# A change to a kernel

A Trainium2 kernel in raw Bass. Each change is traced through the code before it is run; then its result is given, and at the end why.

## The inputs

From the reference program:

~~~python
D_MODEL = 2048
BATCH = 1
SEQ = 256
DEPTH = 1
CHUNK = 64
EPS = 1e-6
MIX_WIDTH = D_MODEL
SSD_HEAD_DIM = 64
SSD_INNER = MIX_WIDTH // 2
SSD_HEADS = SSD_INNER // SSD_HEAD_DIM
SSD_GROUPS = 2
SSD_STATE = 128
SSD_CONV = 4
SSD_CONV_DIM = SSD_INNER + 2 * SSD_GROUPS * SSD_STATE
FOX_HEAD_DIM = 64
FOX_INNER = MIX_WIDTH - SSD_INNER
FOX_HEADS = FOX_INNER // FOX_HEAD_DIM
Q_BLOCK = 128
PEER_HEADS = 8
PEER_N_KEYS = 128
PEER_N_EXPERTS = PEER_N_KEYS * PEER_N_KEYS
PEER_KEY_DIM = 256
PEER_TOPK = 16
PEER_TOKEN_BLOCK = 128
IN_SPLITS = (SSD_INNER, SSD_CONV_DIM, SSD_HEADS, FOX_INNER, FOX_INNER, FOX_INNER, FOX_HEADS)
IN_PROJ_DIM = sum(IN_SPLITS)
N_MEM = 256
HEAD_DIM = 128
N_ATTN_HEADS = 8
ATTN_WIDTH = N_ATTN_HEADS * HEAD_DIM
CONV_CH = D_MODEL // 2
MIX_WIDTH_2 = ATTN_WIDTH + CONV_CH
IN_WIDTH = 3 * ATTN_WIDTH + 2 * CONV_CH
CONV_K = 31
MOBA_BLOCK = 256
MOBA_TOPK = 3
Q_CHUNK = 64
N_BUCKETS = 32
MAX_DISTANCE = 2048
N_CROSS_HEADS = 4
CROSS_HEAD_DIM = 128
def setup_inputs(seed=0):
    out = dict(first_inputs(seed))
    for name, value in second_inputs(seed + 1).items():
        if name != "x":
            out[name + "_2"] = value
    return out
def setup_inputs(seed=0):
    import zlib
    import numpy as np
    out = dict(_drawn_inputs(seed))
    spreads = {}
    factors = {'g_mix_2': 5.426,
     'conv_b_2': 3.152,
     'conv_ln_g_2': 5.822,
     'conv_ln_b_2': 6.466,
     'g_cross_2': 8.0,
     'g_mem_2': 8.0,
     'g_mlp_2': 9.465,
     'g_final_2': 7.911}
    for name, (base, spread) in spreads.items():
        noise = np.random.default_rng([zlib.crc32(name.encode()), seed]).standard_normal(out[name].shape)
        drawn = base * np.exp(spread * noise) if base else spread * noise
        out[name] = __import__('jax').numpy.asarray(drawn.astype(out[name].dtype))
    for name, factor in factors.items():
        out[name] = (out[name] * factor).astype(out[name].dtype)
    return out
~~~

## The kernel

This version passes the check below. Parts that the changes do not touch are left out, as marked.

~~~python
import numpy as np
import concourse.bass as bass
from concourse import mybir
from concourse.alu_op_type import AluOpType as ALU
from contextlib import ExitStack
F32 = mybir.dt.float32
F32R = mybir.dt.float32r
U32 = mybir.dt.uint32
ACT = mybir.ActivationFunctionType
AX = mybir.AxisListType
P = 128
D = 2048
T = 256
TT = T // P
KT = D // P
# ... lines 16 to 22 left out
PEER_HEADS, PEER_KEYS, TOPK = 8, 128, 16
PICKS = PEER_HEADS * TOPK
TBLOCK, TBLOCKS = 32, T // 32
# ... lines 26 to 38 left out
UNIT0, ROUND0 = {}, {}
_u = _g = 0
for _name, _kind, _n in STREAM:
    UNIT0[_name], ROUND0[_name] = _u, _g
# ... lines 43 to 60 left out
class Steps:
    def __init__(self, eng, sem):
        self.eng, self.sem, self.n, self.loops = eng, sem, 0, []
    def did(self, inst):
        inst.then_inc(self.sem, 1)
        self.n += 1
    def wait(self):
        self.eng.wait_ge(self.sem, lin(self.n, *((var, per) for var, per, _ in self.loops)))
    def do(self, inst):
        self.did(inst)
        self.wait()
    def enter(self, var, per):
        self.loops.append((var, per, self.n))
    def leave(self, times):
        _, per, first = self.loops.pop()
        assert self.n - first == per, (self.n - first, per)
        self.n = first + per * times
def lin(const, *terms):
    value = None
    for var, factor in terms:
        if var is None or factor == 0:
            continue
        term = var * factor if factor != 1 else var
        value = term if value is None else value + term
    return const if value is None else value + const
def build(nc, x_in, mem_in, stream, cols_in, consts_in, rows_in, wide_in, wdtf_in, keys_in,
          rel_in, onehot_in, out):
    ctx = ExitStack()
    with ctx:
# ... lines 90 to 107 left out
        a2 = [sb("a2_hi", [P, KT, T], F32R), sb("a2_lo", [P, KT, T], F32R)]
# ... lines 109 to 144 left out
        act0 = at("act0", [P, KT, T], F32, work_at)
# ... lines 146 to 150 left out
        gbuf = at("gbuf", [P, 4, TBLOCKS, 4 * TBLOCK], F32, work_at + 16384)
        pk = work_at + 32768
        top_v = [at(f"top_v{tt}", [P, 16, TOPK], F32, o) for tt, o in enumerate((pk, wdtf_at))]
        top_i = [at(f"top_i{tt}", [P, 16, TOPK], U32, o + 1024) for tt, o in enumerate((pk, wdtf_at))]
        top_f = at("top_f", [P, 16, TOPK], F32, pk + 2048)
        sc = at("sc", [P, TT, PEER_HEADS, TOPK], F32, pk + 3072)
        pos = [at(f"pos{tt}", [P, PEER_HEADS, TOPK], U32, pk + o) for tt, o in enumerate((4096, 12928))]
# ... lines 158 to 166 left out
        stage = at("stage", [P, 2, PEER_KEYS, TBLOCK], F32, a2_at)
# ... lines 168 to 201 left out
        a2_ready = sem("a2_ready")
# ... lines 203 to 246 left out
        g_write = [sem(f"g_write{i}") for i in range(2)]
        g_early = sem("g_early")
        g_full = sem("g_full")
        g_used = sem("g_used")
# ... lines 251 to 276 left out
        gates_d = nc.dram_tensor("gates_scratch", (TBLOCKS, P, PEER_KEYS * TBLOCK), F32, kind="Internal").ap()
        rel_d = nc.dram_tensor("rel_scratch", (ATTN_HEADS, 512), F32, kind="Internal").ap()
        NORMS = ["ln1", "ln2", "gmem", "lnf", "gmix", "gcross", "gmlp", "final"]
        NQ = {n: i for i, n in enumerate(NORMS)}
        BUILDS = ["ln1", "ln2"] + [f"u{r}" for r in range(1, PEER_ROUNDS)] + ["gmem", "gmix", "gcross", "gmlp"]
        BUILDS += [f"up{r}" for r in range(FF_ROUNDS)]
        BQ = {n: 16 * i for i, n in enumerate(BUILDS)}
        TRQ = {n: 16 * i for i, n in enumerate(n for n in BUILDS if n[0] != "u")}
        BUILT = {n: a2 if n == "gmix" else a1 for n in NORMS}
# ... lines 286 to 291 left out
        FOX = dict(CAUSAL, name="fox", heads=FOX_HEADS, d=64, masked=True, p=fox_p, slots=4, t=fox_t, t_slots=2,
                   s_banks=[4], o_banks=[7, 5], heads_out=2, dst=a2, kt=Z_TILES)
        MOBA = dict(CAUSAL, name="moba", heads=ATTN_HEADS, d=P, masked=True, p=moba_p, slots=3, t=moba_t, t_slots=8,
                    s_banks=[4], o_banks=[7, 4], heads_out=1, dst=a1, kt=0)
        CROSS = dict(FULL, name="cross", heads=CROSS_HEADS, d=P, masked=False, p=cross_p, slots=2, t=cross_t, t_slots=2,
                     s_banks=[4, 5], o_banks=[7], heads_out=1, dst=a2, kt=0)
# ... lines 298 to 317 left out
        def _(sp_eng):
# ... lines 319 to 323 left out
            with eng.Fori(1, UNITS // RAW) as g:
                for j in range(RAW):
                    eng.wait_ge(split_done, g * RAW + (j - RAW + 1))
                    eng.dma_start(raw[:, j, :], stream[bass.ds(g * RAW + j, 1), :, :].rearrange("a p n -> p (a n)"))\
                        .then_inc(raw_full[j], 16)
            for tt in range(TT):
                eng.wait_ge(fin, tt + 1)
                eng.dma_start(out[tt * P:(tt + 1) * P, :], x[:, tt, :]).then_inc(s_out, 16)
            eng.wait_ge(s_out, 32)
        @block.gpsimd
        def _(pool):
            eng = nc.gpsimd
            own = Steps(eng, pool_own)
            eng.dma_start(consts[:, :], consts_in).then_inc(s_small, 16)
            eng.dma_start(cols[:, :], cols_in).then_inc(s_small, 16)
            eng.dma_start(rows[:, :], rows_in.partition_broadcast(P)).then_inc(s_small, 16)
            eng.dma_start(wdtf[:, :, :], wdtf_in).then_inc(s_small, 16)
            own.do(eng.memset(stat[:, 12:14], -0.5))
            def rsqrt(name):
                eng.wait_ge(sq_done, TT * (NQ[name] + 1))
                own.do(eng.tensor_scalar(stat[:, 4:6], stat[:, 0:2], 1.0 / D, EPS, ALU.mult, ALU.add))
                eng.tensor_tensor(stat[:, 2:4], stat[:, 4:6], stat[:, 12:14], ALU.pow).then_inc(rs_done, 1)
            rsqrt("ln1")
            rsqrt("ln2")
            eng.wait_ge(mm_done, UNIT0["wq"])
            eng.dma_start(keys[:, :, :], keys_in).then_inc(s_keys, 16)
            def load_gates(r, g):
# ... lines 351 to 367 stand in the diff
            with eng.Fori(1, PEER_ROUNDS) as r:
                with eng.Fori(0, 4) as g:
                    eng.wait_ge(g_used, lin(4 - 16, (r, 16), (g, 4)))
                    load_gates(r, g)
                    eng.wait_ge(g_full, lin(16, (r, 64), (g, 16)))
            eng.dma_start(mem[:, :, :], mem_in.rearrange("(t p) d -> p t d", p=P)).then_inc(s_mem, 16)
            eng.wait_ge(g_used, 16 * PEER_ROUNDS)
            eng.dma_start(wide[:, :], wide_in[0:1, :].partition_broadcast(P)).then_inc(s_wide, 16)
            rsqrt("gmem")
            rsqrt("lnf")
            rsqrt("gmix")
            eng.wait_ge(mm_done, UNIT0["vg"] + 1)
            eng.dma_start(rel_sb[:, :], rel_in).then_inc(s_rel, 16)
            eng.dma_start(oneh_sb[:, :], onehot_in).then_inc(s_rel, 16)
            eng.wait_ge(relT_done, 1)
            eng.dma_start(rel_d[:, 0:REL], relT[:, 0:REL]).then_inc(s_relw, 16)
            eng.wait_ge(s_relw, 16)
            hankel = bass.AP(tensor=rel_d.tensor, offset=0, ap=[[1, P], [512, ATTN_HEADS], [1, T]])
            eng.dma_start(brev[:, :, :], hankel).then_inc(s_brev, 16)
            rsqrt("gcross")
            rsqrt("gmlp")
            eng.wait_ge(mm_done, UNIT0["up0"] + 1)
            eng.dma_start(wide[:, :], wide_in[1:2, :].partition_broadcast(P)).then_inc(s_wide, 16)
            rsqrt("final")
        @block.scalar
        def _(act):
            eng = nc.scalar
            own = Steps(eng, act_own)
            def hi(landed, k):
                eng.wait_ge(raw_full[k % RAW], landed)
                eng.activation(w_hi[k % SPLIT][:, :], raw[:, k % RAW, :], ACT.Copy).then_inc(hi_done, 1)
            def ahead(u, *loops):
                k = u + 2
                eng.wait_ge(mm_done, lin(u + 1, *loops))
                hi(lin(16 * (k // RAW + 1), *((v, n * 16 // RAW) for v, n in loops)), k)
            def feature(name, n, first, evict, r=None, unroll=False):
                u0 = UNIT0[name] + first
                if unroll:
                    for k in range(n):
                        eng.wait_ge(mm_done, lin(u0 + k + 1, (r, RU)))
                        if k == 0:
                            ahead(u0 + k, (r, RU))
                        evict(k // 4, k % 4)
                        if k > 0:
                            ahead(u0 + k, (r, RU))
                    return
                with eng.Fori(0, n // 4) as g:
                    for j in range(4):
                        eng.wait_ge(mm_done, lin(u0 + j + 1, (r, RU), (g, 4)))
                        evict(g, j)
                        ahead(u0 + j, (r, RU), (g, 4))
            def row_units(name, pairs, evict=None, last=False, r=None, skip=0):
                u0 = UNIT0[name] + 8 * skip
                loops = pairs - 1 if last else pairs
                with eng.Fori(0, loops) as g:
                    for j in range(8):
                        ahead(u0 + j, (r, RU), (g, 8))
                        if evict and j % 4 == 3:
                            evict(g, j // 4)
                if last:
                    for j in range(6):
                        ahead(u0 + 8 * loops + j)
            def square(name, src, tt):
                junk = junk_early if name in ("ln1", "ln2", "gmem") else junk_late
                eng.activation(junk[:, :], src[:, tt, :], ACT.Square, accum_out=stat[:, tt:tt + 1]).then_inc(sq_done, 1)
                eng.wait_ge(sq_done, TT * NQ[name] + tt + 1)
            def squares(name, src):
                for tt in range(TT):
                    square(name, src, tt)
            def scaled_tile(name, kt):
                eng.wait_ge(tr_done, TRQ[name] + kt + 1)
                eng.activation(BUILT[name][0][:, kt, :], bank[4 + kt % 4][:, 0:T], ACT.Copy, scale=col(name, kt))\
# ... lines 440 to 443 left out
            def head_exp(a, i):
                h = HEAD0[a["name"]] + i
                eng.wait_ge(at_max, h + 1)
                for q, (c, n) in enumerate(a["segs"]):
                    dst = a["p"][:, i % a["slots"], c:c + n]
                    src = dst if a["masked"] else bank[a["s_banks"][i % 2]][:, c:c + n]
                    eng.activation(dst, src, ACT.Exp, bias=amax[:, i % 4, q:q + 1],
                                   accum_out=asum[:, i % 4, q:q + 1]).then_inc(at_exp, 1)
            def head_copy(a, i):
# ... lines 453 to 456 left out
                eng.activation(a["t"][:, i % a["t_slots"], 0:a["width"]], bank[6][:, 0:a["width"]], ACT.Copy).then_inc(at_tc, 1)
# ... lines 458 to 462 left out
            eng.sem_inc(bank_free, 4)
# ... lines 464 to 466 left out
            eng.activation(wd[0][:, :, :], wdtf[:, :, :], ACT.Copy).then_inc(wd_done, 1)
            scaled_tiles("ln1")
            eng.wait_ge(s_sp, 1)
            eng.activation(dtf[:, :], bank[6][0:32, 0:T], ACT.Copy).then_inc(dtf_done, 1)
# ... lines 471 to 475 left out
            feature("xbc", 12, 0, lambda g, j: eng.activation(
                inT[:, bass.ds(g * 4 + j, 1), :].rearrange("p a t -> p (a t)"), bank[j][:, 0:T], ACT.Copy)
                .then_inc(bank_free, 1))
            def mix_unit(s):
                u = UNIT0["v1"] + s
                eng.wait_ge(mm_done, u + 1)
                if s < 8:
                    if s % 4 == 3:
                        for tt in range(TT):
                            eng.activation(v1[:, tt, (s // 4) * 512:(s // 4) * 512 + 512], bank[2 * (s // 4) + tt][:, :],
                                           ACT.Copy).then_inc(bank_free, 1)
                elif s < 16:
                    eng.activation(inT[:, 4 + s, :], bank[s % 4][:, 0:T], ACT.Silu).then_inc(bank_free, 1)
                elif s < 32:
                    eng.activation(inT[:, 4 + s, :], bank[s % 4][:, 0:T], ACT.Copy, scale=64 ** -0.5 if s % 2 == 0 else 1.0)\
                        .then_inc(bank_free, 1)
                ahead(u)
# ... lines 493 to 518 left out
            for j in range(6, 8):
                ahead(UNIT0["out1"] + j)
            row_units("out1", 1, skip=1)
# ... lines 522 to 524 left out
            for s in range(WQ_STEPS):
                if s in KEYS_AT:
                    h = KEYS_AT[s]
                    eng.wait_ge(sk_done, h + 1)
                    for tt in range(TT):
                        eng.activation(s_sb[tt][:, 2 * h:2 * h + 2, :], bank[4 + h % 4][:, tt * T:tt * T + T]
                                       .rearrange("p (a n) -> p a n", a=2), ACT.Copy).then_inc(sk_copied, 1)
                if s < 16:
                    eng.wait_ge(mm_done, UNIT0["wq"] + s + 1)
                    eng.activation(qT[:, s, :], bank[s % 4][:, 0:T], ACT.Copy).then_inc(bank_free, 1)
                    ahead(UNIT0["wq"] + s)
            def gelu0(g, j):
                eng.activation(act0[:, bass.ds(g * 4 + j, 1), :].rearrange("p a t -> p (a t)"),
                               bank[j][:, 0:T], ACT.Gelu).then_inc(bank_free, 1)
            feature("u0", 16, 0, gelu0, unroll=True)
            for tt in range(TT):
                eng.wait_ge(sm_dve, tt + 1)
                eng.activation(sc[:, tt, :, :], sc[:, tt, :, :], ACT.Exp).then_inc(sm_act, 1)
            for i in range(2):
                eng.sem_inc(g_write[i], 16)
            eng.sem_inc(g_evict, 2)
            with eng.Fori(0, TBLOCKS // 2) as pair:
                for half in range(2):
                    eng.wait_ge(g_write[half], lin(16, (pair, 16)))
                    with eng.Fori(0, TBLOCK // 8) as b:
                        for k in range(2):
                            eng.wait_ge(g_mm, lin(8 + half * TBLOCK + 4 * k + 4, (pair, 2 * TBLOCK), (b, 8)))
                            eng.activation(stage[:, half, :, bass.ds(lin(4 * k, (b, 8)), 4)].rearrange("p n t -> p t n"),
                                           bank[4 + k][:, :].rearrange("p (t n) -> p t n", t=4), ACT.Copy)\
                                .then_inc(g_evict, 1)
# ... lines 555 to 560 stand in the diff
                    eng.wait_ge(tmp_split, lin(BQ["u1"] + j - 3, (r, RT), (g, 4)))
                    eng.activation(tmp[:, j, :], bank[j][:, 0:T], ACT.Gelu).then_inc(tmp_full, 1)
                    eng.wait_ge(tmp_full, lin(BQ["u1"] + j + 1, (r, RT), (g, 4)))
                    eng.sem_inc(bank_free, 1)
                return evict
            with eng.Fori(0, PEER_ROUNDS - 2) as r:
                feature("u1", 16, 0, gelu(r), r, unroll=True)
                row_units("e1", 2, r=r)
            feature("u7", 16, 0, gelu(PEER_ROUNDS - 2), unroll=True)
            for j in range(16):
                if j in (1, 2):
                    eng.wait_ge(s_mem, 16)
                    square("gmem", mem, j - 1)
                if 5 <= j < 13:
                    scaled_tile("gmem", 2 * (j - 5))
                    scaled_tile("gmem", 2 * (j - 5) + 1)
                ahead(UNIT0["e7"] + j)
            eng.wait_ge(resid, 4)
            squares("lnf", x)
            for j in range(8):
                if j == 2:
                    eng.wait_ge(resid, 6)
                    squares("gmix", x)
# ... lines 584 to 587 left out
                if j < 4:
                    eng.activation(ckT[:, j, :], bank[j][:, 0:T], ACT.Copy).then_inc(bank_free, 1)
                ahead(UNIT0["ck"] + j)
            for tt in range(TT):
                eng.activation(cv[:, tt, :], bank[tt][:, :], ACT.Copy).then_inc(bank_free, 1 + 2 * tt)
            def mix2_unit(s):
# ... lines 594 to 596 left out
                if s < 16 and s % 2 == 0:
                    eng.activation(val[:, i, :], bank[s % 4][:, 0:T], ACT.Copy).then_inc(bank_free, 1)
# ... lines 599 to 602 left out
                elif s < 32 and s % 2 == 0:
                    eng.activation(q2[:, i, :], bank[s % 4][:, 0:T], ACT.Copy, scale=128 ** -0.5).then_inc(bank_free, 1)
                elif s < 32:
                    eng.activation(k2[:, i, :], bank[s % 4][:, 0:T], ACT.Copy).then_inc(bank_free, 1)
                elif s in (35, 39):
# ... lines 608 to 610 left out
                    for tt in range(TT):
                        eng.activation(v2[:, tt, c * 512:c * 512 + 512], bank[2 * c + tt][:, :], ACT.Copy)\
                            .then_inc(bank_free, 1)
                ahead(u)
            for s in range(MIX2_STEPS):
                if s == 5:
                    eng.wait_ge(s_relT, 1)
                    eng.activation(relT[:, 0:REL], bank[5][0:ATTN_HEADS, 0:REL], ACT.Copy).then_inc(relT_done, 1)
# ... lines 619 to 635 left out
                for n in (4, 5):
                    for i in range(4 * (n - 4), 4 * (n - 4) + 4) if s == LN_AT + n else ():
                        eng.wait_ge(cn_silu, i + 1)
                        eng.activation(a1[0][:, ATTN_HEADS + i, :], conv[:, i, :], ACT.Copy).then_inc(cn_hi, 1)
                mix2_unit(s)
            row_units("out2", 1, skip=1)
# ... lines 642 to 644 left out
            for s in range(CROSS_STEPS):
# ... lines 646 to 649 left out
                if s < CROSS_HEADS:
                    eng.wait_ge(mm_done, UNIT0["cq"] + s + 1)
                    eng.activation(cqT[:, s, :], bank[s][:, 0:T], ACT.Copy, scale=128 ** -0.5).then_inc(bank_free, 1)
                    ahead(UNIT0["cq"] + s)
            for j in range(4):
                ahead(UNIT0["co"] + j)
# ... lines 656 to 658 left out
            def relu(r, n0):
                def evict(g, j):
# ... lines 661 to 663 left out
                    eng.sem_inc(bank_free, 1)
                return evict
            with eng.Fori(0, FF_ROUNDS - 1) as r:
                feature("up0", 16, 0, relu(r, BQ["up0"]), r)
                row_units("down0", 2, r=r)
            feature(f"up{FF_ROUNDS - 1}", 16, 0, relu(None, BQ[f"up{FF_ROUNDS - 1}"]))
            row_units(f"down{FF_ROUNDS - 1}", 2, last=True)
# ... lines 671 to 673 left out
        def _(dve):
            eng = nc.vector
            own = Steps(eng, dve_own)
            def lo(done, k):
                eng.wait_ge(hi_done, done)
                eng.tensor_tensor(w_lo[k % SPLIT][:, :], raw[:, k % RAW, :], w_hi[k % SPLIT][:, :].bitcast(F32),
                                  ALU.subtract).then_inc(split_done, 1)
            def ahead(u, *loops):
                lo(lin(u + 3, *loops), u + 2)
            def split(dst, kt, src, sig, ap=None):
                h = dst[0][:, kt, :] if ap is None else dst[0][:, ap, :].rearrange("p a t -> p (a t)")
                l = dst[1][:, kt, :] if ap is None else dst[1][:, ap, :].rearrange("p a t -> p (a t)")
                own.do(eng.tensor_copy(h, src))
                eng.tensor_tensor(l, src, h.bitcast(F32), ALU.subtract).then_inc(sig, 1)
            def scaled_lo(name, kt):
                dst = BUILT[name]
                eng.wait_ge(tmp_full, BQ[name] + kt + 1)
                eng.scalar_tensor_tensor(dst[1][:, kt, :], bank[4 + kt % 4][:, 0:T], col(name, kt),
                                         dst[0][:, kt, :].bitcast(F32), ALU.mult, ALU.subtract).then_inc(tmp_split, 1)
# ... lines 693 to 695 left out
            def feature(name, n, first=0, extra=None, steps=0, r=None):
                u0 = UNIT0[name] + first
                with eng.Fori(0, n // 4) as g:
                    own.enter(g, steps)
                    for j in range(4):
                        if j == 0:
                            ahead(u0 + j, (r, RU), (g, 4))
                        if extra:
                            extra(g, j)
                        if j > 0:
                            ahead(u0 + j, (r, RU), (g, 4))
                    own.leave(n // 4)
            def add_chunk(c, pair, done):
                eng.wait_ge(mm_done, done)
                for tt in range(TT):
                    xs = x[:, tt, bass.ds(c, 512)]
                    eng.tensor_tensor(xs, bank[2 * pair + tt][:, :], xs, ALU.add).then_inc(bank_free, 1)
            def row_units(name, pairs, add=True, last=False, r=None, skip=0):
                u0 = UNIT0[name] + 8 * skip
                loops = pairs - 1 if last else pairs
                with eng.Fori(0, loops) as g:
                    for j in range(8):
                        if add and j % 4 == 3:
                            add_chunk(lin((j // 4) * 512 + 1024 * skip, (g, 1024)), j // 4, lin(u0 + j + 1, (r, RU), (g, 8)))
                        ahead(u0 + j, (r, RU), (g, 8))
                if last:
                    for j in range(8):
                        if j < 6:
                            ahead(u0 + 8 * loops + j)
                        if j % 4 == 3:
                            add_chunk(loops * 1024 + (j // 4) * 512, j // 4, u0 + 8 * loops + j + 1)
# ... lines 727 to 729 left out
            def normalise(name, src, dst, wide_n=None):
# ... lines 731 to 733 left out
                for tt in range(TT):
                    if wide_n:
                        i = eng.scalar_tensor_tensor(dst[:, tt, :], src[:, tt, :], stat[:, 2 + tt:3 + tt], wide[:, :],
                                                     ALU.mult, ALU.mult)
                    else:
                        i = eng.tensor_scalar(dst[:, tt, :], src[:, tt, :], stat[:, 2 + tt:3 + tt], None, ALU.mult)
                    i.then_inc(fin if name == "final" else (resid if name == "lnf" else normed), 1)
            def head_max(a, i):
# ... lines 742 to 746 left out
                for q, (c, n) in enumerate(a["segs"]):
                    m = amax[:, i % 4, q:q + 1]
                    if a["masked"]:
                        own.did(eng.tensor_tensor_reduce(a["p"][:, slot, c:c + n], b[:, c:c + n], C("mask", 2 * P - n),
                                                         1.0, NEG, ALU.add, ALU.max, m))
                    else:
                        own.did(eng.tensor_reduce(m, b[:, c:c + n], AX.X, ALU.max))
                own.wait()
                eng.tensor_scalar(amax[:, i % 4, :], amax[:, i % 4, :], -1.0, None, ALU.mult).then_inc(at_max, 1)
            def head_norm(a, i):
# ... lines 757 to 759 left out
                for q, (c, n) in enumerate(a["segs"]):
                    eng.tensor_scalar(a["p"][:, slot, c:c + n], a["p"][:, slot, c:c + n], asum[:, i % 4, q:q + 1],
                                      None, ALU.mult).then_inc(at_p, 1)
            def out_split(a, k):
                eng.wait_ge(at_o, HEAD0[a["name"]] + (k + 1) * a["heads_out"])
                split(a["dst"], a["kt"] + k, bank[a["o_banks"][k % len(a["o_banks"])]][:, 0:T], at_oc)
# ... lines 766 to 769 left out
            eng.tensor_tensor(wd[1][:, :, :], wdtf[:, :, :], wd[0][:, :, :].bitcast(F32), ALU.subtract).then_inc(wd_done, 1)
            scaled_los("ln1")
            eng.wait_ge(s_sp, 2)
            for tt in range(TT):
                own.did(eng.tensor_tensor(sp[:, 0, tt, :], bank[7][:, 32 * tt:32 * tt + 32], rows[:, 0:32], ALU.add))
            own.wait()
            own.do(eng.tensor_scalar(sp[:, 0, :, 16:32], sp[:, 0, :, 16:32], -1.0, None, ALU.mult))
            eng.scalar_tensor_tensor(sp[:, 2, :, :], sp[:, 0, :, :], -1.0, sp[:, 0, :, :], ALU.mult, ALU.min).then_inc(sp_dve, 1)
# ... lines 778 to 781 left out
            own.did(eng.tensor_scalar(sp[:, 5, :, :], sp[:, 4, :, :], 1e-30, None, ALU.max))
            own.wait()
            own.do(eng.reciprocal(sp[:, 5, :, :], sp[:, 5, :, :]))
            own.do(eng.tensor_tensor(sp[:, 5, :, :], sp[:, 5, :, :], sp[:, 1, :, :], ALU.mult))
            eng.wait_ge(sp_act, 3)
            own.do(eng.tensor_tensor(sp[:, 5, :, :], sp[:, 5, :, :], sp[:, 3, :, :], ALU.mult))
            own.do(eng.scalar_tensor_tensor(sp[:, 4, :, :], sp[:, 4, :, :], 0.0, sp[:, 1, :, :], ALU.is_equal, ALU.mult))
            own.do(eng.tensor_tensor(sp[:, 5, :, :], sp[:, 5, :, :], sp[:, 4, :, :], ALU.add))
            own.do(eng.scalar_tensor_tensor(sp[:, 0, :, :], sp[:, 0, :, :], 0.0, sp[:, 5, :, :], ALU.max, ALU.add))
            own.did(eng.tensor_scalar(sp[:, 1, :, 16:32], sp[:, 0, :, 16:32], -1.0, None, ALU.mult))
            for tt in range(TT):
                own.did(eng.scalar_tensor_tensor(sp[:, 1, tt, 0:16], sp[:, 0, tt, 0:16], -1.0, rows[:, 32:48],
                                                 ALU.mult, ALU.mult))
            own.wait()
            eng.memset(stat[:, 10:11], 0.0).then_inc(sp_dve, 1)
            feature("xbc", 12)
            def cumulative():
                eng.wait_ge(s_cum, 1)
                for tt in range(TT):
                    own.did(eng.tensor_scalar(acum[:, tt, :], bank[7][:, 16 * tt:16 * tt + 16], -1.0, None, ALU.mult))
                own.wait()
                own.do(eng.tensor_tensor(acum[:, 2, :], bank[7][:, 32:48], acum[:, 0, :], ALU.add))
                eng.memset(stat[:, 11:12], 0.0).then_inc(cum_dve, 1)
            def convolve(n):
# ... lines 806 to 811 left out
                own.do(eng.tensor_scalar(t, inT[:, i, :], w[3], None, ALU.mult))
                for d in (1, 2, 3):
                    inst = eng.scalar_tensor_tensor(t[:, d:T], inT[:, i, 0:T - d], w[3 - d], t[:, d:T], ALU.mult, ALU.add)
# ... lines 815 to 818 left out
            def masked_cb():
                for g in range(2):
                    eng.wait_ge(cb_done, g + 1)
                    own.did(eng.tensor_tensor(cbm[:, g, 0:T], bank[4 + g][:, 0:T], C("tri", 0, T), ALU.mult))
                    own.did(eng.tensor_tensor(cbm[:, g, T:T + P], bank[4 + g][:, T:T + P], C("tri"), ALU.mult))
                own.wait()
                eng.memset(stat[:, 11:12], 0.0).then_inc(cbm_done, 1)
            def values_dt(n):
                half, tt = n // 2, n % 2
                eng.wait_ge(xs_done, n + 1)
                eng.tensor_tensor(xdt[:, tt, half * 512:half * 512 + 512].rearrange("p (h c) -> p h c", c=64),
                                  bank[6 + n % 2][:, :].rearrange("p (h c) -> p h c", c=64),
                                  sp[:, 0, tt, half * 8:half * 8 + 8].unsqueeze(2).to_broadcast([P, 8, 64]),
                                  ALU.mult).then_inc(xdt_done, 1)
            def segments(h):
# ... lines 834 to 837 left out
                for k, (dst, src, bias) in enumerate([(0, 0, 0), (P, P, 2), (T, P, 1)]):
                    eng.tensor_scalar(seg[:, h % 2, dst:dst + P], b[:, c + src:c + src + P], acum[:, bias, h:h + 1], 0.0,
                                      ALU.add, ALU.min).then_inc(seg_raw, 1)
                eng.wait_ge(seg_raw, 3 * (h + 1))
                eng.sem_inc(seg_done, 1)
            def decay(h):
# ... lines 844 to 846 left out
                eng.tensor_tensor(seg_m[:, h % 6, :], seg[:, h % 2, :], cbm[:, h // 8, :], ALU.mult).then_inc(m_done, 1)
            def gated_y(i):
                eng.wait_ge(y_done, 2 * i + 2)
                own.do(eng.scalar_tensor_tensor(inT[:, i, :], inT[:, i, :], col("dskip", i), bank[6 + i % 2][:, 0:T],
                                                ALU.mult, ALU.add))
                eng.tensor_tensor(inT[:, i, :], inT[:, i, :], inT[:, XBC_TILES + i, :], ALU.mult).then_inc(y_out, 1)
            for s in range(MIX_STEPS):
# ... lines 854 to 874 left out
                if s in (19, 23):
                    g = (s - 19) // 4
                    eng.wait_ge(ms_done, 4 * (g + 1))
                    eng.tensor_scalar(rms[:, g, :], bank[5][:, 0:T], 1.0 / 512, EPS, ALU.mult, ALU.add).then_inc(rv_done, 1)
# ... lines 879 to 881 left out
                if 25 <= s < 29:
                    for i in (2 * (s - 25), 2 * (s - 25) + 1):
                        own.do(eng.scalar_tensor_tensor(inT[:, i, :], inT[:, i, :], col("nw1", i), rms[:, i // 4, :],
                                                        ALU.mult, ALU.mult))
                        split(a2, i, inT[:, i, :], a2_ready)
# ... lines 887 to 893 left out
                ahead(UNIT0["v1"] + s)
            for j in range(6, 8):
                add_chunk((j - 6) * 512, j - 6, UNIT0["out1"] + j + 1)
                ahead(UNIT0["out1"] + j)
            row_units("out1", 1, skip=1)
# ... lines 899 to 901 left out
            def best8(k, jobs):
                ks = slice(8 * k, 8 * k + 8)
                for src, v, i in jobs:
                    own.did(eng.max(v[:, ks], src))
                own.wait()
                for src, v, i in jobs:
                    own.did(eng.max_index(i[:, ks], v[:, ks], src))
                own.wait()
                if k == 0:
                    for src, v, i in jobs:
                        own.did(eng.match_replace(src, v[:, ks], src, NEG))
                    own.wait()
# ... lines 914 to 918 left out
            def sums(h):
                for tt in range(TT):
                    a, b = top_v[tt][:, 2 * h, :], top_v[tt][:, 2 * h + 1, :]
                    own.did(eng.tensor_tensor(cand[:, h % 2, tt, :].rearrange("p (a b) -> p a b", a=TOPK),
                                              a.unsqueeze(2).to_broadcast([P, TOPK, TOPK]),
                                              b.unsqueeze(1).to_broadcast([P, TOPK, TOPK]), ALU.add))
                own.wait()
            waiting = [UNIT0["u0"] + j for j in range(16)]
            def fill():
                ahead(waiting.pop(0))
            for s in range(2 * PEER_HEADS + 6):
# ... lines 930 to 938 left out
                if s < 16:
                    ahead(UNIT0["wq"] + s)
                else:
                    fill()
            for tt in range(TT):
                own.did(eng.tensor_copy(top_f[:, :, :], top_i[tt][:, :, :]))
                tf = top_f[:, :, :].rearrange("p (h two) k -> p h two k", two=2)
                own.did(eng.tensor_copy(first[:, :], sc[:, tt, :, 0]))
                pf = pos[tt][:, :, :].rearrange("p h k -> p (h k)")
                own.did(eng.tensor_scalar(posab[:, 0, :], pf, 4, None, ALU.logical_shift_right))
                own.did(eng.tensor_scalar(posab[:, 1, :], pf, 15, None, ALU.bitwise_and))
                own.wait()
                eng.tensor_tensor(sc[:, tt, :, :], sc[:, tt, :, :],
                                  first[:, :].unsqueeze(2).to_broadcast([P, PEER_HEADS, TOPK]),
                                  ALU.subtract).then_inc(sm_dve, 1)
                own.do(eng.tensor_copy(posf[:, :, :], posab[:, :, :]))
                for half in range(2):
                    if waiting:
                        fill()
                    own.do(eng.tensor_tensor(onehot[:, :, :], C("iota", 0, TOPK).unsqueeze(1).to_broadcast([P, PICKS, TOPK]),
                                             posf[:, half, :].unsqueeze(2).to_broadcast([P, PICKS, TOPK]), ALU.is_equal))
                    oh = onehot[:, :, :].rearrange("p (h k) a -> p h k a", h=PEER_HEADS)
                    own.do(eng.tensor_tensor(oh, oh, tf[:, :, half, :].unsqueeze(2).to_broadcast([P, PEER_HEADS, TOPK, TOPK]),
                                             ALU.mult))
                    if waiting:
                        fill()
                    own.do(eng.tensor_reduce(picked[:, tt, half, :], onehot[:, :, :], AX.X, ALU.add))
            while waiting:
                fill()
            for tt in range(TT):
                eng.wait_ge(sm_act, tt + 1)
                own.do(eng.tensor_reduce(gsum[:, tt, :], sc[:, tt, :, :], AX.X, ALU.add))
                own.do(eng.reciprocal(gsum[:, tt, :], gsum[:, tt, :]))
                eng.tensor_tensor(picked[:, tt, 2, :].rearrange("p (h k) -> p h k", h=PEER_HEADS), sc[:, tt, :, :],
                                  gsum[:, tt, :].unsqueeze(2).to_broadcast([P, PEER_HEADS, TOPK]), ALU.mult)\
                    .then_inc(picks_done, 1)
            eng.wait_ge(pickT_psum, 1)
            own.did(eng.tensor_copy(pickT[:, 0:2, :].rearrange("p a t -> p (a t)"), bank[6][:, :]))
            own.did(eng.tensor_copy(pickT[:, 2, :], bank[7][:, 0:T]))
            own.wait()
            with eng.Fori(0, T // 8) as b:
                for j in range(8):
                    t = lin(j, (b, 8))
                    if j % 4 == 0:
                        eng.wait_ge(g_mm, lin(j + 4, (b, 8)))
                        eng.tensor_tensor(pick_b[:, j:j + 4, :], C("iota").unsqueeze(1).to_broadcast([P, 4, P]),
                                          pickT[:, 1, bass.ds(t, 4)].unsqueeze(2).to_broadcast([P, 4, P]),
                                          ALU.is_equal).then_inc(ohb_done, 1)
                    eng.tensor_scalar(pick_a[:, j, :], C("iota"), pickT[:, 0, bass.ds(t, 1)], pickT[:, 2, bass.ds(t, 1)],
                                      ALU.is_equal, ALU.mult).then_inc(oha_done, 1)
            def gates_of(slot, j):
# ... lines 990 to 1007 stand in the diff
                        eng.wait_ge(g_full, lin(16 * 5, (r, 64), (g, 16)))
                    eng.wait_ge(tmp_full, lin(BQ["u1"] + j + 1, (r, RT), (g, 4)))
                    eng.tensor_tensor(blocks(tmp[:, j, :]), blocks(tmp[:, j, :]), gates_of(g, j), ALU.mult).then_inc(g_used, 1)
                    eng.wait_ge(g_used, lin(16 + j + 1, (r, 16), (g, 4)))
                    split(a2, None, tmp[:, j, :], tmp_split, ap=bass.ds(lin(j, (g, 4)), 1))
                return gated
            with eng.Fori(0, PEER_ROUNDS - 2) as r:
                own.enter(r, 16)
                feature("u1", 16, 0, gated_by(r), 4, r)
                row_units("e1", 2, r=r)
                own.leave(PEER_ROUNDS - 2)
            feature("u7", 16, 0, gated_by(PEER_ROUNDS - 2), 4)
            for j in range(16):
                if j == 4:
                    normalise("gmem", mem, mem)
                if 5 <= j < 13:
                    scaled_lo("gmem", 2 * (j - 5))
                    scaled_lo("gmem", 2 * (j - 5) + 1)
                if j % 4 == 3:
                    add_chunk((j // 4) * 512, (j // 4) % 2, UNIT0["e7"] + j + 1)
                ahead(UNIT0["e7"] + j)
            resid_ready()
            for j in range(8):
                if j == 1:
                    normalise("lnf", x, x, 1)
                if j == 3:
                    normalise("gmix", x, norm)
# ... lines 1035 to 1037 left out
                ahead(UNIT0["ck"] + j)
            tap_done = [0] * CONV_TILES
            def tap(i, d):
                w = COLS["cw2"][0] + (CONV_K - 1 - d) * CONV_TILES + i
                w = cols[:, w:w + 1]
                if d == 0:
                    inst = eng.tensor_scalar(conv[:, i, :], val[:, i, :], w, col("cb2", i), ALU.mult, ALU.add)
                else:
                    eng.wait_ge(dve_own, tap_done[i])
                    inst = eng.scalar_tensor_tensor(conv[:, i, d:T], val[:, i, 0:T - d], w, conv[:, i, d:T], ALU.mult, ALU.add)
                if d == CONV_K - 1:
                    inst.then_inc(cv_done, 1)
                else:
                    own.did(inst)
                    tap_done[i] = own.n
            for s in range(MIX2_STEPS):
                if s >= 2 and s % 2 == 0 and s // 2 - 1 < CONV_TILES:
                    i = s // 2 - 1
                    eng.wait_ge(bank_free, 4 * ROUND0["vg"] + 4 + 2 * i + 2)
                    eng.tensor_tensor(val[:, i, :], val[:, i, :], gate[:, i % 2, :], ALU.mult).then_inc(gated, 1)
# ... lines 1058 to 1068 left out
                if s == LN_AT:
                    eng.wait_ge(mu_done, CONV_TILES)
                    own.do(eng.tensor_scalar(ln_buf[:, 1, :], bank[5][:, 0:T], 1.0 / 1024, None, ALU.mult))
                    for i in range(CONV_TILES):
                        eng.tensor_tensor(conv[:, i, :], conv[:, i, :], ln_buf[:, 1, :], ALU.subtract).then_inc(cen_done, 1)
                if s == LN_AT + 2:
                    eng.wait_ge(var_done, CONV_TILES)
                    eng.tensor_scalar(ln_buf[:, 0, :], bank[5][:, 0:T], 1.0 / 1024, EPS, ALU.mult, ALU.add).then_inc(rv_done, 1)
                if s == LN_AT + 3:
                    eng.wait_ge(rt_done, 3)
                    own.do(eng.reciprocal(ln_buf[:, 0, :], ln_buf[:, 0, :]))
                    for i in range(CONV_TILES):
                        eng.tensor_tensor(conv[:, i, :], conv[:, i, :], ln_buf[:, 0, :], ALU.mult).then_inc(cn_done, 1)
                for n in (4, 5):
                    for i in range(4 * (n - 4), 4 * (n - 4) + 4) if s == LN_AT + n else ():
                        eng.wait_ge(cn_hi, i + 1)
                        eng.tensor_tensor(a1[1][:, ATTN_HEADS + i, :], conv[:, i, :],
                                          a1[0][:, ATTN_HEADS + i, :].bitcast(F32), ALU.subtract).then_inc(a2_ready, 1)
                if s >= MIX2_STEPS - 2:
                    c = s - (MIX2_STEPS - 2)
                    add_chunk(c * 512, c, UNIT0["vg"] + s + 1)
                ahead(UNIT0["vg"] + s)
            row_units("out2", 1, skip=1)
# ... lines 1092 to 1094 left out
            for s in range(CROSS_STEPS):
# ... lines 1096 to 1101 left out
                if s < CROSS_HEADS:
                    ahead(UNIT0["cq"] + s)
            for j in range(4):
                add_chunk(j * 512, j % 2, UNIT0["co"] + j + 1)
                ahead(UNIT0["co"] + j)
# ... lines 1107 to 1109 left out
            def square(r, n0):
                def extra(g, j):
                    eng.wait_ge(tmp_full, lin(n0 + j + 1, (r, RT), (g, 4)))
                    own.do(eng.tensor_tensor(tmp[:, j, :], tmp[:, j, :], tmp[:, j, :], ALU.mult))
                    split(a2, None, tmp[:, j, :], tmp_split, ap=bass.ds(lin(j, (g, 4)), 1))
                return extra
            with eng.Fori(0, FF_ROUNDS - 1) as r:
                own.enter(r, 32)
                feature("up0", 16, 0, square(r, BQ["up0"]), 8, r)
                row_units("down0", 2, r=r)
                own.leave(FF_ROUNDS - 1)
            feature(f"up{FF_ROUNDS - 1}", 16, 0, square(None, BQ[f"up{FF_ROUNDS - 1}"]), 8)
            row_units(f"down{FF_ROUNDS - 1}", 2, last=True)
# ... lines 1123 to 1125 left out
        def _(pe):
# ... lines 1127 to 1139 left out
            def feature(name, n, act_t, r=None, built=None):
                u0, b0 = UNIT0[name], 4 * ROUND0[name]
                with eng.Fori(0, n // 4) as g:
                    for j in range(4):
                        eng.wait_ge(split_done, lin(u0 + j + 1, (r, RU), (g, 4)))
                        eng.wait_ge(bank_free, lin(b0 + j + 1, (r, RB), (g, 4)))
# ... lines 1146 to 1157 left out
            def row_units(name, pairs, act_t, r=None, ready=None, skip=0):
                u0, b0 = UNIT0[name] + 8 * skip, 4 * ROUND0[name] + 4 * skip
                with eng.Fori(0, pairs) as g:
                    for j in range(8):
                        c = j // 4
                        eng.wait_ge(split_done, lin(u0 + j + 1, (r, RU), (g, 8)))
                        if j % 4 == 0:
                            eng.wait_ge(bank_free, lin(b0 + 2 * c + 2, (r, RB), (g, 4)))
                        if ready and c == 0:
                            ready(j)
                        row_unit(j, bank[2 * c:2 * c + 2], act_t, 4 * (j % 4), j % 4 == 0, j % 4 == 3)
# ... lines 1169 to 1172 left out
            def turn_tile(name, src, kt):
                if kt >= 4:
                    eng.wait_ge(tmp_split, BQ[name] + kt - 3)
                for tt in range(TT):
                    last = eng.transpose(bank[4 + kt % 4][:, tt * P:tt * P + P], src[:, tt, kt * P:kt * P + P], C("ident"))
                last.then_inc(tr_done, 1)
            def turn(name, src):
                for kt in range(KT):
                    turn_tile(name, src, kt)
# ... lines 1182 to 1189 left out
            def head_turn(a, i):
# ... lines 1191 to 1194 left out
                for src, dst in a["turns"]:
                    last = eng.transpose(bank[6][:, dst:dst + P], a["p"][:, i % a["slots"], src:src + P], C("ident"))
                last.then_inc(at_t, 1)
            def head_out(a, i, values):
# ... lines 1199 to 1205 left out
                for m, (kb, src, w, dst) in enumerate(a["pv"]):
                    last = mm(o[p0:p0 + d, dst:dst + w], values(i, kb), a["t"][:, i % a["t_slots"], src:src + w],
# ... lines 1208 to 1214 left out
            for kt in range(KT):
                for n, (w, h) in enumerate([(0, 0), (0, 1), (1, 0)]):
# ... lines 1217 to 1235 left out
            def values_turn(n):
                half, tt = n // 2, n % 2
                if n == 0:
                    eng.wait_ge(cum_dve, 1)
                eng.wait_ge(xbc_done, 8 + 4 * half)
                if n >= 2:
                    eng.wait_ge(xdt_done, n - 1)
                for i in range(4):
                    last = eng.transpose(bank[6 + n % 2][:, i * P:i * P + P], inT[:, half * 4 + i, tt * P:tt * P + P], C("ident"))
# ... lines 1245 to 1311 left out
            def out1_unit(j):
                c, k = OUT1_ORDER[j]
                eng.wait_ge(split_done, UNIT0["out1"] + j + 1)
                if k == 0:
                    eng.wait_ge(bank_free, 4 * ROUND0["out1"] + 2 * c + 2)
                    eng.wait_ge(a2_ready, Z_TILES)
                if k >= 2:
                    eng.wait_ge(at_oc, 4 * (k - 1))
                row_unit(j, bank[2 * c:2 * c + 2], a2, 4 * k, k == 0, k == 3)
# ... lines 1321 to 1338 left out
            row_units("out1", 1, a2, skip=1)
# ... lines 1340 to 1366 left out
            eng.sem_inc(g_mm, 8)
            with eng.Fori(0, T // 8) as b:
# ... lines 1369 to 1377 left out
            row_units("e0", 2, a2, ready=lambda j: eng.wait_ge(a2_ready, Z_TILES + 4 * j + 4))
            with eng.Fori(0, PEER_ROUNDS - 2) as r:
                feature("u1", 16, a1, r)
                row_units("e1", 2, a2, r, hidden("u1", r))
            feature("u7", 16, a1)
            for j in range(16):
# ... lines 1384 to 1394 left out
                row_unit(j, bank[2 * c:2 * c + 2], a2, 4 * (j % 4), j % 4 == 0, j % 4 == 3)
# ... lines 1396 to 1441 left out
            def mix2_unit(s):
                eng.wait_ge(split_done, UNIT0["vg"] + s + 1)
                if s < 32:
                    eng.wait_ge(bank_free, 4 * ROUND0["vg"] + s + 1)
                    feature_unit(s, a2, "gmix" if s == 0 else None)
                elif s < 40:
# ... lines 1448 to 1450 left out
                    row_unit(s, bank[2 * c:2 * c + 2], a2, 4 * (s % 4), s % 4 == 0, s % 4 == 3)
                else:
# ... lines 1453 to 1457 left out
                    else:
                        eng.wait_ge(a2_ready, Z_TILES + 16 + 4 * (k - 1))
# ... lines 1460 to 1463 left out
            row_units("out2", 1, a1, skip=1)
# ... lines 1465 to 1483 left out
            for j in range(4):
                eng.wait_ge(split_done, u0 + j + 1)
                eng.wait_ge(bank_free, 4 * r0 + 2 * j + 2)
                row_unit(j, bank[2 * (j % 2):2 * (j % 2) + 2], a2, 0, True, True)
            eng.wait_ge(normed, 12)
            turn("gmlp", norm)
            with eng.Fori(0, FF_ROUNDS) as r:
                feature("up0", 16, a1, r, "gmlp")
                row_units("down0", 2, a2, r, hidden("up0", r))
# ... lines 1493 to 1523 left out
def kernel(**inputs):
# ... lines 1525 to 1528 left out
    z, xbc, dt, q, k, v, f = np.split(w_in, np.cumsum([1024, 1536, 16, 1024, 1024, 1024]), axis=1)
    w2 = a["w_in_2"][0]
    q2, k2, v2, val2, gate2 = np.split(w2, [1024, 2048, 3072, 4096], axis=1)
# ... lines 1532 to 1566 left out
~~~

## The check

Each version is built for the chip and then run in the instruction-level simulator with its race detector on. The run must end, and the outputs must be finite and agree with the reference within bounds. A version can fail by a data race, a semaphore race, a deadlock, NaN or inf, wrong values, a read of memory that it has not written, or a refusal by the build. The simulator fills memory that was never written with NaN and refuses most reads of bytes that still belong to an earlier tile.

## Change 1, to the kernel above

~~~diff
--- before.py
+++ after.py
@@ -351,17 +351,9 @@
                 src = gates_d[:, :, bass.ds(lin(0, (r, 16 * TBLOCK), (g, 4 * TBLOCK)), 4 * TBLOCK)]
                 eng.dma_start(gbuf[:, bass.ds(g, 1), :, :].rearrange("p a b n -> p (a b) n"),
                               src.rearrange("b p n -> p b n")).then_inc(g_full, 16)
-            def load_part(g, b0, b1, full):
-                src = gates_d[b0:b1, :, g * 4 * TBLOCK:(g + 1) * 4 * TBLOCK]
-                eng.dma_start(gbuf[:, g, b0:b1, :], src.rearrange("b p n -> p b n")).then_inc(full, 16)
-            eng.wait_ge(g_write[0], 16 * (TBLOCKS // 2 + 1))
-            eng.wait_ge(g_write[1], 16 * (TBLOCKS // 2))
-            for g in range(2):
-                load_part(g, 0, TBLOCKS - 1, g_early)
-            eng.wait_ge(g_write[1], 16 * (TBLOCKS // 2 + 1))
-            for g in range(2):
-                load_part(g, TBLOCKS - 1, TBLOCKS, g_full)
-                eng.wait_ge(g_full, 16 * (g + 1))
+            eng.sem_inc(g_full, 32)
+            for i in range(2):
+                eng.wait_ge(g_write[i], 16 * (TBLOCKS // 2 + 1))
             with eng.Fori(2, 4) as g:
                 load_gates(None, g)
                 eng.wait_ge(g_full, lin(16, (g, 16)))
@@ -555,6 +547,9 @@
                     eng.wait_ge(g_evict, lin(2 + (half + 1) * (TBLOCK // 4), (pair, TBLOCK // 2)))
                     eng.dma_start(gates_d[bass.ds(lin(half, (pair, 2)), 1), :, :].rearrange("b p n -> p (b n)"),
                                   stage[:, half, :, :].rearrange("p n t -> p (n t)")).then_inc(g_write[half], 16)
+                    eng.activation(gbuf[:, 0:2, bass.ds(lin(half, (pair, 2)), 1), :].rearrange("p g b n -> p (g b) n"),
+                                   stage[:, half, 0:8, :].rearrange("p (g n) t -> p g (n t)", g=2), ACT.Copy)\
+                        .then_inc(g_early, 1)
             row_units("e0", 2)
             def gelu(r):
                 def evict(g, j):
@@ -990,18 +985,27 @@
                 return gbuf[:, bass.ds(slot, 1), :, j * TBLOCK:(j + 1) * TBLOCK].rearrange("p a b t -> p (a b) t")
             def blocks(ap):
                 return ap.rearrange("p (b t) -> p b t", t=TBLOCK)
-            eng.wait_ge(g_early, 32)
-            with eng.Fori(0, 4) as g:
-                own.enter(g, 4)
-                for j in range(4):
-                    if j == 0:
-                        eng.wait_ge(g_full, lin(16, (g, 16)))
-                    tile0 = act0[:, bass.ds(lin(j, (g, 4)), 1), :].rearrange("p a t -> p (a t)")
-                    eng.tensor_tensor(blocks(tile0), blocks(tile0), gates_of(g, j), ALU.mult).then_inc(g_used, 1)
-                    eng.wait_ge(g_used, lin(j + 1, (g, 4)))
-                    split(a2, None, tile0, a2_ready, ap=bass.ds(lin(j, (g, 4)), 1))
-                own.leave(4)
-            row_units("e0", 2)
+            def gated0(g):
+                tiles = [act0[:, 4 * g + j, :] for j in range(4)]
+                eng.wait_ge(g_full, 16 * (g + 1))
+                for j, tile in enumerate(tiles):
+                    eng.tensor_tensor(blocks(tile), blocks(tile), gates_of(g, j), ALU.mult).then_inc(g_used, 1)
+                for j, tile in enumerate(tiles):
+                    eng.wait_ge(g_used, 4 * g + j + 1)
+                    own.did(eng.tensor_copy(a2[0][:, 4 * g + j, :], tile))
+                own.wait()
+                for j, tile in enumerate(tiles):
+                    eng.tensor_tensor(a2[1][:, 4 * g + j, :], tile, a2[0][:, 4 * g + j, :].bitcast(F32), ALU.subtract)\
+                        .then_inc(a2_ready, 1)
+            eng.wait_ge(g_early, TBLOCKS)
+            gated0(0)
+            for j in range(8):
+                if j < 3:
+                    gated0(j + 1)
+                if j % 4 == 3:
+                    add_chunk((j // 4) * 512, j // 4, UNIT0["e0"] + j + 1)
+                ahead(UNIT0["e0"] + j)
+            row_units("e0", 1, skip=1)
             def gated_by(r):
                 def gated(g, j):
                     if j == 0:
~~~

### Trace

1. Hunks in order.
 - Pool: `load_part`, its two `g_early` DMAs, its two `g_full` DMAs and the first three `g_write` waits go. In come `eng.sem_inc(g_full, 32)` and waits for both `g_write` semaphores at `16 * (TBLOCKS // 2 + 1)`. The loads of slots 2 and 3 stay.
 - Scalar engine, gates loop: after each block's DMA of `stage` to `gates_d`, an added `activation` Copy goes from `stage[:, half, 0:8, :]` to `gbuf[:, 0:2, block, :]`, incrementing `g_early` by 1.
 - Vector engine: the gating `Fori` becomes an unrolled `gated0(g)` writing `a2[0]`, `a2[1]` and `act0`, guarded by `g_early` and `g_full`. It is interleaved with units 0 to 7 of `e0`; `row_units("e0", 1, skip=1)` does the rest.

2. Are the bytes in slots 0 and 1 the same as before?
 - With `TBLOCK` = 32 and `TBLOCKS` = 8, `gbuf` is [128, 4, 8, 128] fp32. The old load for slot g took columns g*128 to g*128+127 of `gates_d[b]`. A row of that tensor is written from `p (n t)`, so these are keys 4g to 4g+3 over 32 tokens.
 - The new source is keys 0 to 7, rearranged `p (g n) t -> p g (n t)` with g=2: group 0 is keys 0..3, group 1 is keys 4..7. The destination block is 2*pair+half, running 0, 1, ..., 7. The values match.

3. Are the new operands legal?
 - Source and destination are fp32 in SBUF, 2 by 128 elements per partition. The output merge `p g b n -> p (g b) n` has b of size 1. `gates_d[bass.ds(..., 1), ...]` in the kept DMA likewise merges a size-1 axis whose stride does not match its neighbour, so this is no clear refusal.

4. Does the Copy read `stage` after it has been written?
 - It follows `eng.wait_ge(g_evict, lin(2 + (half + 1) * (TBLOCK // 4), (pair, TBLOCK // 2)))`. For pair 0, half 0 that is 10: the initial 2 plus 8 evictions. For pair 3, half 1 it is 2+16+48 = 66, all 64 evictions. The read is covered.
 - Half 0 is next overwritten one pair later by the same engine, after its own `g_evict` wait for half 1, which is met only once evictions issued behind the Copy have finished.

5. Semaphore counts.
 - `g_full`: 32 from the Pool, then 48 and 64 from loads g=2 and g=3. The Pool's own waits are 48 and 64. Later rounds expect 80 for r=0, g=0 (`16 * 5`), which is 64 plus one load. The numbering holds.
 - `g_early`: eight single increments, awaited at 8. `g_used`: 4 per `gated0`, 16 in total, as before; the tile wait is 4g+j+1. `a2_ready`: 4 per group, matching the PE's `Z_TILES + 4 * j + 4`. `own` counts 16 copies, as the 16 splits did.

6. Can the interleaving deadlock?
 - PE unit j of `e0` (j < 4) needs group j. `gated0(0)` precedes the loop and `gated0(j+1)` runs in trip j, so group 3 is issued at j=2, before `add_chunk` at j=3 waits for unit 3's matmul. Group 2 waits for `g_full` 48, which the Pool supplies after DMAs that the scalar engine has already issued.
 - `ahead(e0+j)` still covers units 0..7, and `skip=1` covers 8..15 with column offset 1024. No cycle appears.

7. Removed waits: which ordering went with them?
 - Formerly the vector engine's first wait was `g_early` 32, met by loads issued after the Pool's `g_write[0]` >= 80 and `g_write[1]` >= 64. The next was `g_full` 16, met by a load issued after `g_write[1]` >= 80. So every DMA out of `stage` had completed before the vector engine touched `a2`.
 - That matters because `stage = at("stage", [P, 2, PEER_KEYS, TBLOCK], F32, a2_at)`. Each half is 128*32*4 = 16384 bytes. `a2[0]` and `a2[1]` are each 16*256*4 = 16384 bytes. By its address name, `stage` lies on `a2`: half 0 on `a2_hi`, and half 1 on `a2_lo` if the two are adjacent (the allocation of `a2_at` is left out).

8. What do the new waits prove?
 - `g_full` 16 and 32: the Pool executes `eng.sem_inc(g_full, 32)` before its `g_write` waits. Both values are therefore reached with no block known to be written. `gated0(0)` and `gated0(1)` pass these at once.
 - `g_early` 8: the eight Copies have finished reading `stage`. Each Copy comes after its block's `dma_start` in the scalar queue, but that only means the DMA was issued. The DMA page states that only the full completion semaphore says a transfer is finished.

9. Does some other wait imply that the last DMAs are complete?
 - `g_write[half]` starts at 16. The scalar engine waits for 16+16*pair, so pair 3 waits for 64, proving DMAs of pairs 0 to 2 only. The DMAs of block 6 (half 0) and block 7 (half 1) raise the values to 80, which only the Pool's `eng.wait_ge(g_write[i], 16 * (TBLOCKS // 2 + 1))` awaits.
 - The Pool passes that on to the vector engine only through `g_full` 48, which `gated0(2)` awaits.

10. Run the end by hand.
 - The scalar engine issues block 7's DMA (128 partitions, 16 KiB each, 2 MiB), then its 256-element Copy, and `g_early` becomes 8. By the DMA page a 2 MiB transfer takes several microseconds.
 - The vector engine then multiplies `act0` tiles 0..3 and runs `own.did(eng.tensor_copy(a2[0][:, 4 * g + j, :], tile))` for g=0. These land at bytes 0 to 4095 of `a2_hi`, which is `stage` half 0, keys 0 to 31, the source of block 6's DMA.
 - It then writes `a2[1]` tiles 0..3, and tiles 4..7 in `gated0(1)`: with the adjacent layout, the source of block 7's DMA, likely still in flight. Nothing orders any of these writes after those reads. The suspicion stands.

11. Remaining places. `gbuf` slots 0 and 1 are now written from block 0 onward rather than after most blocks. Whether another tile on those bytes is still live falls in left-out lines. The Pool's loads into slots 2 and 3 do follow both `g_write` waits.

12. Weighing. Data, counts, unit order and the `gbuf` reads all hold. The fault is that the vector engine writes `a2` over `stage` while the DMAs of blocks 6 and 7 are ordered against it by nothing, because `g_full` was pre-incremented. The missing order holds on every schedule, so the race detector should report it before any wrong gate value in `gates_d` could reach the comparison. The forecast is a data race.

Verdict before the run: it fails with a data race (chance of passing: 6 in 100).

### Result

The version read memory that it had not written, or went out of bounds.

~~~text
RuntimeError: Attempt to read data for sbuf tensor stage_110 (id: 67) accessed memory that's potentially conflicting with
  - a2_lo_57 (line 92, 
~~~

## Trying a fix

Step 10 found it, on the premises of steps 7 to 9: `stage_110` (id 67) is the tensor being read, `a2_lo_57` (line 92, where the message is cut) the conflicting one. The Pool's `sem_inc(g_full, 32)` must follow both `g_write` waits, so that one place covers every `gated0` write.

~~~diff
--- before.py
+++ after.py
@@ -352,7 +352,7 @@
                 eng.dma_start(gbuf[:, bass.ds(g, 1), :, :].rearrange("p a b n -> p (a b) n"),
                               src.rearrange("b p n -> p b n")).then_inc(g_full, 16)
-            eng.sem_inc(g_full, 32)
             for i in range(2):
                 eng.wait_ge(g_write[i], 16 * (TBLOCKS // 2 + 1))
+            eng.sem_inc(g_full, 32)
             with eng.Fori(2, 4) as g:
                 load_gates(None, g)
~~~

Both `g_write` semaphores reach 80 only after blocks 6 and 7 have left `stage`. `g_full` 16 then orders `gated0(0)` and all later `a2` writes behind those reads. The totals stay 32, 48, 64 and 80, and the Pool waits on nothing that the vector engine supplies there, so no cycle arises. The direct Copies and `g_early` remain. The remaining risk is another tile on `gbuf` slots 0 and 1 in left-out lines; a pass is likely. Chance of passing: 88 in 100.

The patched version stopped with an error in the simulator.

~~~text
RuntimeError: Attempt to update semaphore #169 g_full in software dma but it must start at 0 and instead its value is 32
~~~

### A second try, on top of the first

The `stage_110` message is gone; the new one shows a second fault of the change that the first hid, and that the moved line kept. Semaphore #169, `g_full`, is first used by a GpSimd DMA in `load_gates(None, 2)`, after `eng.sem_inc(g_full, 32)` had made it 32. The Trainium skill's DMA page requires 0 at the first DMA use. A repair has to drop that increment and lower every later count by 32: slots 2 and 3 give 16 and 32, the first load of the next round 48. Slots 0 and 1 then have no `g_full` value, so the vector engine itself must wait for both `g_write` semaphores at 80. `g_write` is also raised by hand, but its DMAs are issued from the scalar engine and ran; the message names only software DMA.

~~~diff
--- before.py
+++ after.py
@@ -354,13 +354,12 @@
             for i in range(2):
                 eng.wait_ge(g_write[i], 16 * (TBLOCKS // 2 + 1))
-            eng.sem_inc(g_full, 32)
             with eng.Fori(2, 4) as g:
                 load_gates(None, g)
-                eng.wait_ge(g_full, lin(16, (g, 16)))
+                eng.wait_ge(g_full, lin(16 - 32, (g, 16)))
             with eng.Fori(1, PEER_ROUNDS) as r:
                 with eng.Fori(0, 4) as g:
                     eng.wait_ge(g_used, lin(4 - 16, (r, 16), (g, 4)))
                     load_gates(r, g)
-                    eng.wait_ge(g_full, lin(16, (r, 64), (g, 16)))
+                    eng.wait_ge(g_full, lin(16 - 32, (r, 64), (g, 16)))
             eng.dma_start(mem[:, :, :], mem_in.rearrange("(t p) d -> p t d", p=P)).then_inc(s_mem, 16)
             eng.wait_ge(g_used, 16 * PEER_ROUNDS)
@@ -988,5 +987,6 @@
             def gated0(g):
                 tiles = [act0[:, 4 * g + j, :] for j in range(4)]
-                eng.wait_ge(g_full, 16 * (g + 1))
+                if g >= 2:
+                    eng.wait_ge(g_full, 16 * (g - 1))
                 for j, tile in enumerate(tiles):
                     eng.tensor_tensor(blocks(tile), blocks(tile), gates_of(g, j), ALU.mult).then_inc(g_used, 1)
@@ -999,4 +999,6 @@
                         .then_inc(a2_ready, 1)
             eng.wait_ge(g_early, TBLOCKS)
+            for i in range(2):
+                eng.wait_ge(g_write[i], 16 * (TBLOCKS // 2 + 1))
             gated0(0)
             for j in range(8):
@@ -1010,5 +1012,5 @@
                 def gated(g, j):
                     if j == 0:
-                        eng.wait_ge(g_full, lin(16 * 5, (r, 64), (g, 16)))
+                        eng.wait_ge(g_full, lin(16 * 3, (r, 64), (g, 16)))
                     eng.wait_ge(tmp_full, lin(BQ["u1"] + j + 1, (r, RT), (g, 4)))
                     eng.tensor_tensor(blocks(tmp[:, j, :]), blocks(tmp[:, j, :]), gates_of(g, j), ALU.mult).then_inc(g_used, 1)
~~~

`g_full` now moves only by DMA, from 0. The Pool waits for 16 and 32, then from 48 at r = 1; the vector engine waits for 16, 32, then from 48 at its r = 0, so the counts agree. Its `g_write` waits at 80 keep all `a2` writes behind the reads of `stage`. The risks are a `g_full` count or a live tile on `gbuf` in left-out lines; both look unlikely. Chance of passing: 87 in 100.

The patched version passed the check.

The run confirms the counts and the added `g_write` waits together; none of the six edits was tested alone, and the patched version was not run on a chip. The patch cures both faults. It orders a little more than the rule asks: the `act0` multiplies of `gated0(0)` wait too, though only `a2` writes need to. "must follow" and "itself must wait" are too strong: vector waits sufficed, and a separate Pool signal could replace them. "A repair has to drop that increment and lower every later count by 32" is too strong as well: what is refused is a `g_full` above 0 at its first software DMA, and keeping DMAs for the first counts, as before the change, also avoids it.

## Why change 1 failed

An engine may overwrite a DMA's source bytes only once that DMA is known to be complete, as by its full completion count; issuing the DMA does not show that the bytes have been read. Before the change, `g_full` 16 came from a load issued after both `g_write` waits. On a chip (not run), block 7's row in `gates_d` could receive `a2` values, which `load_gates` later reads. The second rule: a software DMA's semaphore starts at 0; `load_part` supplied that first use before the change.

The trace in hindsight. Steps 7 to 10 found the first fault; the wrong verdict comes from step 12: "The missing order holds on every schedule, so the race detector should report it". It assumed which check speaks first. The check's own text prints that the simulator "refuses most reads of bytes that still belong to an earlier tile", and here two names share bytes. That rule made a refused read possible as the first report, beside a data race.

Step 5 added up `g_full` correctly but did not ask what it holds at its first DMA. "The numbering holds" is true of the totals and misses the second fault: 32 where 0 is required. Step 12 repeats the miss when it lists "counts" among the things that "all hold". The open question of step 11 on `gbuf` slots 0 and 1 did not become a failure in the patched version, which still makes the Copies into them.

To carry over. When a change moves a consumer off a DMA-fed path, check that writes to bytes aliased with a DMA's source still wait, directly or through a chain of waits, for that DMA's full completion count. Where two tensor names share the bytes, expect this simulator's ownership check to be able to report the fault before its race detector. When DMAs are removed from a semaphore that GpSimd DMAs raise, lower the later counts rather than adding the missing amount by hand before its first DMA.
